# A change to a kernel

A Trainium2 kernel in Tile. Each change is traced through the code before it is run; then its result is given, and at the end why.

## The inputs

From the reference program:

~~~python
D_MODEL = 2048
BATCH = 1
SEQ = 256
DEPTH = 2
LRU_WIDTH = D_MODEL // 2
LRU_HEADS = 4
LRU_BLOCK = LRU_WIDTH // LRU_HEADS
CONV_WIDTH = 4
LRU_C = 8.0
HGRN_WIDTH = D_MODEL // 2
HGRN_EXPAND = 128
HGRN_HEADS = HGRN_WIDTH // HGRN_EXPAND
HGRN_HEAD_V = HGRN_WIDTH // HGRN_HEADS
HGRN_CHUNK = 64
ATTN_HEADS = 16
HEAD_DIM = D_MODEL // ATTN_HEADS
ROPE_DIM = HEAD_DIM // 4
ROPE_THETA = 500000.0
DILATED_GROUPS = ((128, 1), (512, 4), (2048, 16))
DSWA_BLOCK = 128
D_FF = 4 * D_MODEL
NORM_EPS = 1e-6
N_EVEN = (DEPTH + 1) // 2
N_ODD = DEPTH // 2
IN_SPLITS = (LRU_WIDTH, 2 * LRU_WIDTH, 2 * LRU_WIDTH + HGRN_WIDTH,
             2 * LRU_WIDTH + 2 * HGRN_WIDTH, 2 * LRU_WIDTH + 3 * HGRN_WIDTH)
IN_COLS = 2 * LRU_WIDTH + 4 * HGRN_WIDTH
kernel_name = 'hybrid_rglru_hgrn2_dilated_swa'
F32 = jnp.float32
~~~

The reference program's inputs, by name, type and shape:

~~~text
x: float32 [1, 256, 2048]
positions: int32 [1, 256]
norm_mix: float32 [2, 2048]
norm_mlp: float32 [2, 2048]
final_norm: float32 [2048]
rec_w_in: float32 [1, 2048, 6144]
rec_conv_w: float32 [1, 4, 1024]
rec_conv_b: float32 [1, 1024]
lru_w_a: float32 [1, 4, 256, 256]
lru_b_a: float32 [1, 1024]
lru_w_i: float32 [1, 4, 256, 256]
lru_b_i: float32 [1, 1024]
lru_lambda: float32 [1, 1024]
hgrn_lb_logits: float32 [3, 1024]
hgrn_g_norm: float32 [1, 1024]
rec_w_out: float32 [1, 2048, 2048]
attn_w_qkv: float32 [1, 2048, 6144]
attn_w_o: float32 [1, 2048, 2048]
mlp_w1: float32 [2, 2048, 8192]
mlp_w2: float32 [2, 8192, 2048]
~~~

## The kernel

This version passes the check below. Parts that the changes do not touch are left out, as marked.

~~~python
import math
from contextlib import ExitStack
import numpy as np
import concourse.bass as bass
import concourse.tile as tile
from concourse import mybir
from concourse._compat import with_exitstack
F32 = mybir.dt.float32
F32R = mybir.dt.float32r
BF16 = mybir.dt.bfloat16
I32 = mybir.dt.int32
I8 = mybir.dt.int8
AF = mybir.ActivationFunctionType
OP = mybir.AluOpType
AX = mybir.AxisListType
PSUM = bass.MemoryType.PSUM
P = 128
S = 256
D = 2048
KB = D // P
EPS = 1e-6
LEVELS = (1, 2, 4, 8, 16)
NLEV = len(LEVELS)
COLS = {}
# ... lines 25 to 30 left out
NCOL = _at
TC_ID, TC_LNC, TC_FREQ, TC_SIGN = 0, 128, 512, 513
NTAB = 514
@with_exitstack
def trunk_kernel(ctx, tc, x, xtok, cols, tab, masks, pos, fin, w_in, w_gate, w_out, w_qkv, w_o, w1, w2, out):
    nc = tc.nc
    pool = lambda name, bufs=1, **kw: ctx.enter_context(tc.tile_pool(name=name, bufs=bufs, **kw))
    cst = pool("cst")
    act = pool("act")
    wraw = pool("wraw", 3)
    whi = pool("whi", 3)
    wlo = pool("wlo", 3)
    tmp = pool("tmp", 2)
    mixers = ExitStack()
    pmm = pool("pmm", 3, space=PSUM)
    psc = pool("psc", 1, space=PSUM)
    stream = lambda: tc.high_priority(offset=PRIO)
    urgent = lambda: tc.high_priority(offset=URGENT)
    V, A, T = nc.vector, nc.scalar, nc.tensor
    xall = act.tile([P, KB * S], F32, name="xall")
    xin = xall.rearrange("p (k s) -> p k s", s=S)
    xres = xall.rearrange("p (j d) -> p j d", j=2)
    bufa = act.tile([P, KB, 2 * S], F32R, name="bufa")
    bufb = act.tile([P, KB, 2 * S], F32R, name="bufb")
    units = []
    made = {}
    order_of = lambda src: ORDERS[0 if src is w1 else 2 if src is w_o else 1]
    def plan2(src, i):
        for what, u in order_of(src):
            units.append((src, None if u is None else i + u, what, i))
    where = {"x": (w_in, lambda i: i, 1), "y": (w_in, lambda i: 8 + i, 1), "g": (w_gate, lambda i: i, 1),
             "v": (w_in, lambda i: 16 + 16 * i, 4), "h": (w_in, lambda i: 20 + i // 4 * 16 + i % 4 * 3, 3)}
    for step in ORDER.split():
        src, first, n = where[step[0]]
        units.extend((src, first(int(step[1])) + i) for i in range(n))
    units.extend((w_out, 4 * n + g) for n in range(4) for g in (2, 3, 0, 1))
    for layer in range(2):
        if layer:
            for v, heads in ((0, 24), (32, 8)):
                plan2(w_qkv, v)
                units.extend((w_qkv, v + 8 + i) for i in range(heads))
            plan2(w_o, 0)
            units.extend((w_o, 8 + i) for i in range(8))
        for q in range(4):
            for src in (w1, w2):
                for n in range(0, 4, 2):
                    plan2(src, layer * 64 + q * 16 + 4 * n)
    at = [0, 0]
    class Weights:
        def __init__(self, raw, step=2048):
            self.raw = raw
            self.hi = whi.tile([P, 2048], F32R, name="hi")
            self.lo = wlo.tile([P, 2048], F32R, name="lo")
            for at in range(0, 2048, step) if step else ():
                self.split(at, step)
        def split(self, at, n):
            h, l = self.part(at, n)
            w = self.raw[:, at:at + n]
            A.copy(h, w)
            V.tensor_tensor(l, w, h.bitcast(F32), OP.subtract)
        def part(self, at, n):
            return self.hi[:, at:at + n], self.lo[:, at:at + n]
    def fetch():
# ... lines 94 to 96 left out
        at[0] += 1
        src, i = units[u][:2]
        with stream():
            if len(units[u]) > 2:
                combine(u, *units[u])
                return
            r = wraw.tile([P, 2048], F32, name="raw")
            nc.sync.dma_start(r, src[i])
            made[u] = Weights(r, 1024)
    held = {}
    def combine(u, src, i, what, i0):
        def load(name, j, home=wraw):
            held[name] = home.tile([P, 2048], F32, name="raw" if home is wraw else name)
            nc.sync.dma_start(held[name], src[j])
        def add(to, x, y):
            V.tensor_tensor(held[to], held[x], held[y], OP.add)
        if what == "a":
            load("t1", i0 + 4, both)
            load("a", i)
            held["s"] = both.tile([P, 2048], F32, name="s")
            add("s", "a", "t1")
        elif what in ("n", "d"):
            load(what, i)
        ahead = units[u + 1][2:3] if u + 1 < len(units) else ()
        if ahead == ("t2",):
            load("c", i0 + 5)
            nc.gpsimd.dma_start(held["t1"], src[i0 + 5], accum_op=OP.add)
            add("s", "s", "c")
        made[u] = Weights(held[{"t1": "s", "t2": "s", "t3": "t1", "t4": "s"}.get(what, what)])
        if what == "c":
            nc.gpsimd.dma_start(held["s"], src[i0 + 1], accum_op=OP.add)
    def fetch_first():
        for u in range(4):
            at[0] += 1
            r = wraw.tile([P, 2048], F32, name="raw")
            src, i = units[u]
            n = (4, 2, 1, 1)[u]
            for m in range(n):
                ks = slice(4 * u + m * 4 // n, 4 * u + (m + 1) * 4 // n)
                ws = slice(m * 2048 // n, (m + 1) * 2048 // n)
                nc.sync.dma_start(xin[:, ks], x[:, ks])
                nc.sync.dma_start(r[:, ws], src[i][:, ws])
                if m == 0 and n > 1:
                    made[u] = Weights(r, 0)
                for k in range(ks.start, ks.stop):
                    split_to(bufa[:, k], xin[:, k], col("nmix0", k))
                if n > 1:
                    made[u].split(m * 2048 // n, 2048 // n)
                else:
                    made[u] = Weights(r, 1024)
    def unit(src, i):
        u = at[1]
        assert units[u][0] is src and units[u][1] in (None, i), (u, i)
        at[1] += 1
        if u + 2 >= at[0]:
            fetch()
        return made.pop(u)
    chain = []
    def mm(*args, **kw):
        chain[:] = [after(T.matmul(*args, **kw), chain)]
    def turn(out_, in_):
        chain[:] = [after(T.transpose(out_, in_, ident), chain)]
    later, turns = [], []
    def flush(due=None):
        todo = later[:due]
        del later[:due]
        for f in todo:
            f()
    def turn_some(age=2):
        for t in turns:
            t[0] += 1
        for _ in range(2):
            if turns and turns[0][0] >= age:
                turns.pop(0)[1]()
    def after(ins, names):
        ins = getattr(ins, "ins", ins)
        for n in names:
            tc.add_manual_dep(ins, n, NOSYNC, reason="order on one engine")
        return ins.name
    tables = {AF.Exp: 0, AF.Tanh: 0, AF.Sigmoid: 1, AF.Sqrt: 2, AF.Sin: 3}
    luts = {"kind": None, "now": [], "before": []}
    spare = cst.tile([P, 1], F32, name="spare")
    def lut(out_, in_, func, **kw):
        i = A.activation(out_, in_, func, **kw)
        if luts["kind"] != tables[func]:
            luts.update(kind=tables[func], before=luts["now"], now=[])
        luts["now"].append(after(i, luts["now"][:1] or luts["before"]))
    def cross(p, w, jobs, parts="hl"):
        for part in parts:
            for blk, mov, first, last in jobs:
                h, l = w.part(blk * P, P)
                if part == "h":
                    mm(p, h, mov, start=first, stop=False, skip_group_check=True)
                else:
                    mm(p[:, S:], l, mov[:, :S], start=False, stop=last, skip_group_check=True)
    def direct(p, w, jobs):
        p = p[:, :S]
        for blk, mov, first, last in jobs:
            h, l = w.part(blk * P, P)
            mm(p, h, mov[:, :S], start=first, stop=False)
            mm(p, h, mov[:, S:], start=False, stop=False)
            mm(p, l, mov[:, :S], start=False, stop=last)
    HA, XA, YA = direct, direct, direct
    def split_to(dst, src, gain=None):
        if gain is None:
            h, l = dst[..., :S], dst[..., S:]
            A.copy(h, src)
            V.tensor_tensor(l, src, h.bitcast(F32), OP.subtract)
        else:
            A.activation(dst[:, :S], src, AF.Copy, scale=gain)
            V.scalar_tensor_tensor(dst[:, S:], src, gain, dst[:, :S].bitcast(F32),
                                   op0=OP.mult, op1=OP.subtract)
    c_ = cst.tile([P, NCOL], F32, name="c_")
    col = lambda n, i=0, w=1: c_[:, COLS[n][0] + i:COLS[n][0] + i + w]
    ones = cst.tile([P, P], F32, name="ones")
    V.memset(ones, 1.0)
    lut(spare, ones[:, :1], AF.Exp)
    warm = psc.tile([P, P], F32, name="po", bufs=1)
    for _ in range(WARM):
        T.matmul(warm, ones, ones, start=True, stop=True)
    with tc.high_priority():
        nc.scalar.dma_start(c_, cols)
        fetch_first()
    tab_ = cst.tile([P, NTAB], F32, name="tab_")
    nc.sync.dma_start(tab_, tab)
    msk = cst.tile([P, NLEV, P], I8, name="msk")
    nc.sync.dma_start(msk, masks)
    ident = tab_[:, TC_ID:TC_ID + P]
    lnc = tab_[:, TC_LNC:TC_LNC + 384]
    epsc = cst.tile([P, 1], F32, name="epsc")
    V.memset(epsc, EPS)
    one = ones[:, :1]
    class FirstNorm:
        def __init__(self):
            self.ss, self.n = [], 0
        def add(self, blk):
            self.n += 1
            q = wk.tile([P, S], F32, name="t1", bufs=2)
            A.activation(q, blk, AF.Square)
            if self.n == 1:
                self.ss.append(wk.tile([P, S], F32, name="q", bufs=1))
                V.tensor_copy(self.ss[0], q)
            elif self.n < KB:
                V.tensor_tensor(self.ss[0], self.ss[0], q, OP.add)
            else:
                self.ss.append(q)
        def mean(self):
            p = psc.tile([P, 512], F32, name="pt", bufs=1)
            for j in range(2):
                for i, q in enumerate(self.ss):
                    T.matmul(p[:, 2 * j:2 * j + 1], q[:, j * P:j * P + P], one, start=i == 0, stop=i == 1)
            m = tmp.tile([P, 2], F32, name="nm2", bufs=2)
            V.tensor_scalar(m, p[:, 0:4:2], 1.0 / D, EPS, op0=OP.mult, op1=OP.add)
            return m
    class Norm:
        def __init__(self):
            self.ss = tmp.tile([P, 2, 4], F32, name="ss", bufs=2)
        def add(self, j, n):
            q = tmp.tile([P, S], F32, name="z").bitcast(BF16)
            A.activation(q, xres[:, j, n * 512:n * 512 + 512], AF.Square, accum_out=self.ss[:, j, n:n + 1])
        def mean(self):
            m = tmp.tile([P, 2], F32, name="nm2", bufs=2)
            V.tensor_reduce(m, self.ss, AX.X, OP.add)
            V.tensor_scalar(m, m, 1.0 / D, EPS, op0=OP.mult, op1=OP.add)
            return m
        def inv_mean(self):
            m = self.mean()
            V.reciprocal(m, m)
            return m
    def over_tokens(r, turn=lambda o, i: T.transpose(o, i, ident)):
        p = psc.tile([P, 512], F32, name="pt", bufs=1)
        for j in range(2):
            turn(p[:, j * P:j * P + P], r[:, j:j + 1].to_broadcast([P, P]))
        return p[:, :S]
    def rstd(nrm):
        r = tmp.tile([P, 2], F32, name="nr2", bufs=2)
        rsqrt(r, nrm.mean(), 2)
        return r
    def rsqrt(r, v, n):
        t = tmp.tile([P, n], F32, name=f"rs{n}", bufs=2)
        V.tensor_scalar(t.bitcast(I32), v.bitcast(I32), 1, None, op0=OP.logical_shift_right)
        V.tensor_scalar(r.bitcast(I32), t.bitcast(I32), -1.0, float(0x5F3759DF), op0=OP.mult, op1=OP.add)
        for _ in range(3):
            V.tensor_tensor(t, r, r, OP.mult)
            V.scalar_tensor_tensor(t, t, -0.5, v, op0=OP.mult, op1=OP.mult)
            V.scalar_tensor_tensor(r, t, 1.5, r, op0=OP.add, op1=OP.mult)
    def tokens(src, i0, mov, kgs=(0, 1, 2, 3), by_k=False):
        ks = PAIRED if src is w_o else range(KB)
        ps = [pmm.tile([P, 512], F32, name="p") for _ in range(2)]
        for g in kgs:
# ... lines 287 to 289 left out
            for j, i in order:
# ... lines 291 to 293 left out
                xl = mov[:, k, S + j * P:S + j * P + P]
                first, last = g == kgs[0] and i == 0, g == kgs[-1] and i == 3
                mm(ps[j], xh, h, start=first, stop=False)
                mm(ps[j], xh, l, start=False, stop=False)
# ... lines 298 to 300 left out
    def tokens_group(src, i0, rt=None, by_k=False, kgs=(0, 1, 2, 3)):
        ps = tokens(src, i0, bufa, kgs, by_k)
        v = vgs.tile([P, 2, 512], F32, name="vg")
        with urgent():
            for j in range(2):
                A.activation(v[:, j], ps[j], AF.Copy, scale=1.0 if rt is None else rt[:, j:j + 1])
        return v
    def project(src, i, mov, acc=None):
        w = unit(src, i)
        p = pmm.tile([P, 512], F32, name="p")
        jobs = [(k, mov[:, k], k == 0, k == KB - 1) for k in range(KB)]
        (acc or cross)(p, w, jobs)
        return p
    vgs = mixers.enter_context(tc.tile_pool(name="vgs", bufs=1))
    wk = mixers.enter_context(tc.tile_pool(name="wk", bufs=2))
# ... lines 316 to 319 left out
    rs = tmp.tile([P, S], F32, name="nr", bufs=1)
    A.copy(rs, over_tokens(rt))
    nc.sync.dma_start(xres, xtok)
    sp = cst.tile([P, 8], F32, name="sp")
    lam = col("lam", 0, 8)
    e1 = cst.tile([P, 8], F32, name="e1")
    e2 = cst.tile([P, 8], F32, name="e2")
    e3 = cst.tile([P, 8], F32, name="e3")
# ... lines 328 to 340 left out
    sp8 = cst.tile([P, 8], F32, name="sp8")
    V.tensor_scalar(sp8, sp, -8.0, None, op0=OP.mult)
    sp4 = cst.tile([P, 8], F32, name="sp4")
    V.tensor_scalar(sp4, sp, -4.0, None, op0=OP.mult)
    lb = cst.tile([P, 8], F32, name="lb")
    omlb = cst.tile([P, 8], F32, name="omlb")
    ex = cst.tile([P, 24], F32, name="ex")
# ... lines 348 to 358 left out
    def scaled(p, z, acc=None):
        with urgent():
            if acc is direct:
                V.tensor_tensor(z, p[:, :S], rs, OP.mult)
            else:
                t = wk.tile([P, S], F32, name="t1", bufs=2)
                A.copy(t, p[:, S:])
                V.tensor_tensor(z, p[:, :S], t, OP.add)
                V.tensor_tensor(z, z, rs, OP.mult)
    def normed(p, name, bufs=2, acc=None):
        z = wk.tile([P, S], F32, name=name, bufs=bufs)
        scaled(p, z, acc)
        return z
    def halves(t, c, second):
        return t.rearrange("p (n two c) -> p n two c", two=2, c=c)[:, :, int(second), :]
    def hgrn_v(i):
        v = tokens_group(w_in, 16 + i * 16, rt if i else None, by_k=not i)
        if not i:
            for j in range(2):
                A.activation(v[:, j], v[:, j], AF.Copy, scale=rt[:, j:j + 1])
        return v
    def hgrn(hd, vg):
        u0 = 16 + (hd // 4) * 16 + 4 + (hd % 4) * 3
        oml = omlb[:, hd:hd + 1]
        qk = wk.tile([P, 2 * S], F32, name="qk", bufs=3)
# ... lines 384 to 390 left out
        f = wk.tile([P, S], F32, name="f", bufs=3)
# ... lines 392 to 394 left out
        pd = psc.tile([P, 2, P], F32, name="pd", bufs=1)
# ... lines 396 to 398 left out
        st = wk.tile([P, 3, P], F32, name="st", bufs=3)
# ... lines 400 to 404 left out
        while c <= 128:
            pl = psc.tile([P, 2, 64], F32, name="pl", bufs=2)
            if c == 128:
                plf = pl.rearrange("p j c -> p (j c)")
                T.matmul(plf, kq[:, :P], qp[:, P:], start=True, stop=True)
                A.copy(st[:, 2], plf)
                break
            for j in range(2):
                js = slice(j * P, j * P + P)
                T.matmul(pl[:, j], kq[:, js], halves(qp[:, js], c, True), start=True, stop=True)
            if c <= 16:
                lv = LEVELS.index(c)
                V.copy_predicated(halves(stf, c, True), msk[:, lv].rearrange("p (n c) -> p n c", c=c),
                                  pl.rearrange("p j (n c) -> p (j n) c", c=c))
            elif c == 32:
                for n in range(2):
                    ps_ = slice(64 * n, 64 * n + 32)
                    A.copy(st[ps_, :2, 64 * n + 32:64 * n + 64], pl[ps_, :, 32 * n:32 * n + 32])
            else:
                A.copy(st[:64, :2, 64:], pl[:64])
            n = S // (2 * c)
            tt = tot.rearrange("p (n two) -> p n two", two=2)
# ... lines 427 to 431 left out
            nt = wk.tile([P, n], F32, name=f"tot{n}", bufs=2)
            V.tensor_tensor(nt, tt[:, :, 0], tt[:, :, 1], OP.mult)
            tot = nt
            c *= 2
        vs = slice((hd % 4) * P, (hd % 4) * P + P)
        po = psc.tile([P, 2, P], F32, name="po", bufs=1)
        T.matmul(po[:, 0], st[:, 0], vg[:, 0, vs], start=True, stop=True)
        T.matmul(po[:, 1], st[:, 2], vg[:, 0, vs], start=True, stop=False)
        T.matmul(po[:, 1], st[:, 1], vg[:, 1, vs], start=False, stop=True)
        o = wk.tile([P, 2, P], F32, name="ho", bufs=2)
        hs = wk.tile([P, 2], F32, name="hs", bufs=2)
        for j in range(2):
            A.activation(o[:, j], po[:, j], AF.Square, accum_out=hs[:, j:j + 1])
        V.tensor_scalar(hs, hs, 1.0 / P, EPS, op0=OP.mult, op1=OP.add)
        hr = wk.tile([P, 2], F32, name="hr", bufs=2)
        rsqrt(hr, hs, 2)
        for j in range(2):
            A.activation(o[:, j], po[:, j], AF.Copy, scale=hr[:, j:j + 1])
        pt = psc.tile([P, 2, P], F32, name="pt", bufs=1)
        for j in range(2):
            T.transpose(pt[:, j], o[:, j], ident)
        p = project(w_in, u0 + 2, bufa, HA)
        z = normed(p, "hz", 4, HA)
        g = wk.tile([P, S], F32, name="g", bufs=2)
        lut(g, z, AF.Sigmoid)
        V.scalar_tensor_tensor(g, z, col("gn", hd), g, op0=OP.mult, op1=OP.mult)
        V.tensor_tensor(g, pt.rearrange("p j c -> p (j c)"), g, OP.mult)
        split_to(bufb[:, 8 + hd], g)
    xc = wk.tile([P, 8, S], F32, name="xc", bufs=1)
    def lru_in(b):
        p = project(w_in, b, bufa, XA)
        xp = wk.tile([P, S + 4], F32, name="xp", bufs=1)
        V.memset(xp[:, :4], 0.0)
        scaled(p, xp[:, 4:], XA)
        A.activation(xc[:, b], xp[:, 4:], AF.Identity, bias=col("conv_b", b), scale=col("conv_w", 24 + b))
        for i in range(3):
            V.scalar_tensor_tensor(xc[:, b], xp[:, 1 + i:1 + i + S], col("conv_w", 8 * i + b), xc[:, b],
                                   op0=OP.mult, op1=OP.add)
        split_to(bufb[:, b], xc[:, b])
    def lru_gates(gp):
        w = unit(w_gate, gp)
        gr = wk.tile([P, 4, S], F32, name="gr", bufs=1)
        gi = wk.tile([P, 4, S], F32, name="gi", bufs=1)
        for m in range(4):
            b = 4 * gp + m
            for gate, (g, bname) in enumerate(((gr, "b_a"), (gi, "b_i"))):
                p = pmm.tile([P, 512], F32, name="p")
                direct(p, w, [(gate * 8 + 2 * m + k, bufb[:, (b // 2) * 2 + k], k == 0, k == 1)
                              for k in range(2)])
                with urgent():
                    lut(g[:, m], p[:, :S], AF.Sigmoid, bias=col(bname, b))
        for m in range(4):
# ... lines 484 to 494 left out
    def lru_out(b):
        p = project(w_in, 8 + b, bufa, YA)
        y = tmp.tile([P, S], F32, name="z")
        scaled(p, y, YA)
        q = wk.tile([P, S], F32, name="q", bufs=1)
        A.activation(q, y, AF.Square, scale=math.sqrt(0.044715))
        V.scalar_tensor_tensor(q, q, 1.0, y, op0=OP.add, op1=OP.mult)
        lut(q, q, AF.Sigmoid, scale=2.0 * math.sqrt(2.0 / math.pi))
        V.tensor_tensor(y, y, q, OP.mult)
        V.tensor_tensor(y, y, xc[:, b], OP.mult)
        split_to(bufb[:, b], y)
    vgroups = {}
    for step in ORDER.split():
        i = int(step[1])
        if step[0] == "v":
            vgroups[i] = hgrn_v(i)
        elif step[0] == "h":
            hgrn(i, vgroups[i // 4])
        else:
            {"x": lru_in, "y": lru_out, "g": lru_gates}[step[0]](i)
    mixers.close()
    pairs = ExitStack()
    def open_pairs(layer):
        pool_ = pairs.enter_context(tc.tile_pool(name=f"pair{layer}", bufs=1))
        return pool_, pool_.tile([P, 4, 2, 512], F32R, name="formh")
    def part_forms(f, k, m, at, src):
        hi, lo = (f[:, k:k + m, h].rearrange("p m (f c) -> p m f c", f=4)[:, :, at] for h in range(2))
        A.copy(hi, src)
        V.tensor_tensor(lo, src, hi.bitcast(F32), OP.subtract)
    def combos(s1, s2, s3, s4, a11, a21, a12, a22):
        V.tensor_tensor(s1, a21, a22, OP.subtract)
        V.tensor_tensor(s3, a11, a21, OP.subtract)
        V.tensor_tensor(s2, s1, a11, OP.subtract)
        V.tensor_tensor(s4, a12, s2, OP.add)
    both = ctx.enter_context(tc.tile_pool(name="both", bufs=1))
    formx = both.tile([P, 4, 2, 512], F32R, name="formx")
    pair, formh = open_pairs(0)
    def add_res(ps, n, nrm, scale=None):
        at = slice(n * 512, n * 512 + 512)
        with urgent():
            for j in range(2):
                V.scalar_tensor_tensor(xres[:, j, at], ps[j], 1.0 if scale is None else scale[:, j:j + 1],
                                       xres[:, j, at], op0=OP.mult, op1=OP.add)
                if nrm:
                    nrm.add(j, n)
    def to_features(n, gname, forms=None):
        def work(half):
            k = 4 * n + 2 * half
            with urgent():
                p = psc.tile([P, 2, S], F32, name="pl", bufs=2)
                for j in range(2):
                    for i in range(2):
                        turn(p[:, i, j * P:j * P + P], xres[:, j, (k + i) * P:(k + i) * P + P])
                if forms is None:
                    for i in range(2):
                        split_to(bufa[:, k + i], p[:, i], col(gname, k + i))
                    return
                z = pair.tile([P, 2, 2, P], F32, name="y4" if half else "y21")
                for i in range(2):
                    A.activation(z[:, i], p[:, i].rearrange("p (j c) -> p j c", j=2), AF.Copy, scale=col(gname, k + i))
                split_to(bufa[:, k:k + 2], z.rearrange("p i j c -> p i (j c)"))
                a11, a21, a12, a22 = (z[:, i, j] for i in range(2) for j in range(2))
                combos(a22, a11, a21, a12, a11, a21, a12, a22)
                part_forms(forms, k // 2, 1, slice(0, 4), z.rearrange("p i j (one c) -> p one (i j) c", one=1))
        turns.extend([-half if forms else 0, lambda half=half: work(half)] for half in range(2))
    def out_project(src, gname, kgs, ns=range(4), nrm=None):
        nrm = nrm or Norm()
        for n in ns:
            add_res(tokens(src, 4 * n, bufb, kgs), n, nrm)
            to_features(n, gname, formx if n < 2 else None)
        return nrm
    nrm = out_project(w_out, "nmlp0", (2, 3, 0, 1))
    def blocks(src, i0, n0, mov, forms, events, final):
        plain = lambda j, k: (mov[:, k, j * P:j * P + P], mov[:, k, S + j * P:S + j * P + P])
        form = lambda f, k: (forms[:, k, 0, f * P:f * P + P], forms[:, k, 1, f * P:f * P + P])
        side = {"a": lambda i: plain(0, 2 * i), "d": lambda i: plain(0, 2 * i + 1), "t4": lambda i: plain(1, 2 * i + 1),
                "t1": lambda i: form(3, i), "t2": lambda i: form(0, i), "t3": lambda i: form(1, i),
                "c": lambda i: form(2, i)}
        alpha, delta, gamma = (pmm.tile([P, 512], F32, name="p") for _ in range(3))
        beta = psc.tile([P, 512], F32, name="pt" if src is w_qkv and i0 else "po" if n0 else "pd", bufs=1)
        bank = {"a": beta, "t1": psc.tile([P, 512], F32, name="po", bufs=1) if src is w_o else alpha, "t2": beta, "c": alpha, "t3": beta, "d": gamma, "t4": beta}
        sums = {(0, 0): gamma, (0, 1): beta, (1, 0): alpha, (1, 1): delta}
        opened = []
        def times(bank, w, get):
            for i in range(4):
                h, l = w.part(i * 512, 512)
                xh, xl = get(i)
                mm(bank, xh, h, start=not any(b is bank for b in opened), stop=False, skip_group_check=True)
                opened.append(bank)
                mm(bank, xh, l, start=False, stop=False, skip_group_check=True)
                mm(bank, xl, h, start=False, stop=i == 3, skip_group_check=True)
        plains, done = [0, 0], []
        for what, u in order_of(src):
            w = unit(src, None if u is None else i0 + 4 * n0 + u)
            due = len(later)
            done.append(what)
            if what != "n":
                times(bank[what], w, side[what])
                if what in events:
                    events[what](bank[what])
                elif what == "c" and plains[1] == 2:
                    final(1, 0, alpha)
            else:
                n, g = divmod(u, 4)
                plains[n] += 1
                for j in (1, 0) if n else (0, 1):
                    times(sums[n, j], w, lambda i, j=j, g=g: plain(j, 4 * g + i))
                    if plains[n] == 2 and (n, j, "c" in done) != (1, 0, False):
                        final(n, j, sums[n, j])
                flush(due)
            turn_some()
    def to_h(n, tiles):
        def work():
            ps = []
            for y in tiles:
                ps.append(psc.tile([P, 4, P], F32, name="pl", bufs=2))
                for i in range(4):
                    turn(ps[-1][:, i], y[:, i * P:i * P + P])
            with urgent():
                for j, p in enumerate(ps):
                    h = bufb[:, 4 * n:4 * n + 4, j * P:j * P + P]
                    A.copy(h, p)
                    V.tensor_tensor(bufb[:, 4 * n:4 * n + 4, S + j * P:S + j * P + P], p, h.bitcast(F32), OP.subtract)
                if n < 2:
# ... lines 619 to 624 left out
                    for v, at in ((z, slice(1, 4, 2)), (t, slice(0, 4, 2))):
                        part_forms(formh, 2 * n, 2, at, v.rearrange("p (m two) c -> p m two c", two=2))
        later.append(work)
    def first(i0, n0):
        keep, tiles = {}, {}
        def hold(name, copy, bufs=1):
            def event(bank):
                with urgent():
                    keep[name] = pair.tile([P, 512], F32, name=name, bufs=bufs)
                    copy(keep[name], bank)
            return event
        def relu2(n, j, y, src):
            A.activation(y, src, AF.Relu)
            A.activation(y, y, AF.Square)
            tiles[n, j] = y
            if (n, 1 - j) in tiles:
                to_h(n0 + n, (tiles[n, 0], tiles[n, 1]))
        def u3(bank):
            with urgent():
                y = keep["y4"]
                V.tensor_tensor(y, y, bank, OP.subtract)
                V.tensor_tensor(y, keep["delta"], y, OP.add)
                relu2(1, 1, y, y)
        def final(n, j, bank):
            with urgent():
                if (n, j) == (1, 1):
                    keep["delta"] = bank
                elif (n, j) == (0, 1):
                    y = pair.tile([P, 512], F32, name="y21")
                    relu2(0, 1, y, bank)
                else:
                    y = keep["y2" if n else "y1"]
                    V.tensor_tensor(y, bank, y, OP.subtract if n else OP.add)
                    relu2(n, j, y, y)
        blocks(w1, i0, n0, bufa, formx, {"a": hold("y1", A.copy, 2), "t1": hold("y4", V.tensor_copy), "t2": hold("y2", A.copy),
                                             "t3": u3}, final)
    def second(i0, n0, nrm, r2, r2n, done, gains=None, src=w2, forms=None):
        def to_x(bank, j, n, r, last):
            at = slice(n * 512, n * 512 + 512)
            with urgent():
                V.scalar_tensor_tensor(xres[:, j, at], bank, r if isinstance(r, float) else r[:, j:j + 1],
                                       xres[:, j, at], op0=OP.mult, op1=OP.add)
                if nrm and last:
                    nrm.add(j, n)
        def e5(bank):
            to_x(bank, 1, n0 + 1, r2, False)
            if src is w_o:
                to_x(bank, 0, n0 + 1, r2, False)
        def u2(bank):
            to_x(bank, 0, n0 + 1, r2n, False)
            if gains:
                gains()
        def u3(bank):
            to_x(bank, 1, n0 + 1, r2n, True)
            done(n0 + 1)
        blocks(src, i0, n0, bufb, forms or formh,
               {"a": lambda b: to_x(b, 0, n0, r2, False), "t1": e5, "t2": u2, "t3": u3},
               lambda n, j, b: to_x(b, j, n0 + n, r2, (n, j) != (1, 1)))
        done(n0)
    def mlp(layer, nrm, nxt, gname):
        fing = []
        def gains():
            for n, name in enumerate(("y1", "y1", "y2", "y4")):
                fing.append(pair.tile([P, 512], F32, name=name, bufs=2 if n < 2 else 1))
                nc.gpsimd.dma_start(fing[n], bass.AP(tensor=fin.tensor, offset=fin.offset + 512 * n,
                                                     ap=[[0, P], [1, 512]]))
        r2 = nrm.inv_mean()
        r2n = tmp.tile([P, 2], F32, name="r2n", bufs=2)
        V.tensor_scalar(r2n, r2, -1.0, None, op0=OP.mult)
        if not gname:
            lut(spare, epsc, AF.Sqrt)
        for q in range(4):
            ends = nxt if q == 3 else None
            def done(n):
                if ends is None:
                    return
                if gname:
                    to_features(n, gname, formx if n < 2 else None)
                elif n != LAST:
                    def gain(n=n, at=slice(n * 512, n * 512 + 512)):
                        for j in range(2):
                            V.tensor_tensor(xres[:, j, at], xres[:, j, at], fing[n], OP.mult)
                    if n < 2:
                        turns.append([-3, gain])
                    else:
                        with urgent():
                            gain()
            for n in (0, 2):
                first(layer * 64 + q * 16, n)
            for n in (0, 2):
                second(layer * 64 + q * 16, n, ends, r2, r2n, done, gains if ends and not gname and not n else None)
        return fing
    nx1 = Norm()
    mlp(0, nrm, nx1, "nmix1")
    pairs.close()
    vgs = mixers.enter_context(tc.tile_pool(name="vgs1", bufs=1))
    wk = mixers.enter_context(tc.tile_pool(name="wk2", bufs=2))
    angles = {}
    swap = [(i + 16) % 32 for i in range(32)]
    def rotary():
        ppi = wk.tile([32, S], I32, name="ra", bufs=2)
        nc.gpsimd.dma_start(ppi, bass.AP(tensor=pos.tensor, offset=pos.offset, ap=[[0, 32], [1, S]]))
        ang = wk.tile([32, S], F32, name="rb", bufs=2)
        cosT = wk.tile([32, S], F32, name="cosT", bufs=1)
        sinT = wk.tile([32, S], F32, name="sinT", bufs=1)
        after(V.tensor_copy(ang, ppi), lastv)
        V.tensor_scalar(ang, ang, tab_[:32, TC_FREQ:TC_FREQ + 1], None, op0=OP.mult)
        MAGIC = 12582912.0
        V.tensor_scalar(cosT, ang, 1.0 / (2.0 * math.pi), None, op0=OP.mult)
        V.tensor_scalar(cosT, cosT, MAGIC, None, op0=OP.add)
        V.tensor_scalar(cosT, cosT, MAGIC, None, op0=OP.subtract)
        rest = 2.0 * math.pi
        for bits in (5, 13, 21, None):
            part = rest if bits is None else math.floor(rest * 2.0 ** bits) / 2.0 ** bits
            rest -= part
            V.scalar_tensor_tensor(ang, cosT, -part, ang, op0=OP.mult, op1=OP.add)
        PI = float(np.nextafter(np.float32(math.pi), np.float32(0)))
        V.tensor_scalar(cosT, ang, math.pi / 2, None, op0=OP.add)
        V.tensor_scalar(sinT, cosT, math.pi, -2.0 * math.pi, op0=OP.is_gt, op1=OP.mult)
        V.tensor_tensor(cosT, cosT, sinT, OP.add)
        V.tensor_scalar(cosT, cosT, PI, -PI, op0=OP.min, op1=OP.max)
        V.tensor_scalar(sinT, ang, PI, -PI, op0=OP.min, op1=OP.max)
        lut(cosT, cosT, AF.Sin)
        lut(sinT, sinT, AF.Sin)
        V.tensor_scalar(sinT, sinT, tab_[:32, TC_SIGN:TC_SIGN + 1], None, op0=OP.mult)
        angles.update(cos=cosT, sin=sinT)
    def rope(t):
        a = wk.tile([32, S], F32, name="ra", bufs=2)
        b = wk.tile([32, S], F32, name="rb", bufs=2)
        V.stream_shuffle(a, t[:32], swap)
        V.tensor_tensor(b, t[:32], angles["cos"], OP.mult)
        V.tensor_tensor(a, a, angles["sin"], OP.mult)
        V.tensor_tensor(t[:32], a, b, OP.add)
    def scores(u0):
        p = project(w_qkv, u0, bufa)
        q = normed(p, "hz", 3)
        rope(q)
        p = project(w_qkv, u0 + 1, bufa)
        k = normed(p, "hz", 3)
        rope(k)
        ps_ = psc.tile([P, 384], F32, name="pl", bufs=2)
        T.matmul(ps_[:, :P], q[:, :P], k[:, :P], start=True, stop=True)
        T.matmul(ps_[:, P:], q[:, P:], k, start=True, stop=True)
        s = wk.tile([P, 384], F32, name="as", bufs=2)
        V.scalar_tensor_tensor(s, ps_, P ** -0.5, lnc, op0=OP.mult, op1=OP.add)
        nm = wk.tile([P, 2], F32, name="nm", bufs=2)
        ll = wk.tile([P, 2], F32, name="ll", bufs=2)
        for j, sl in enumerate((slice(0, P), slice(P, 384))):
            V.tensor_reduce(nm[:, j:j + 1], s[:, sl], AX.X, OP.max, negate=True)
            lut(s[:, sl], s[:, sl], AF.Exp, bias=nm[:, j:j + 1], accum_out=ll[:, j:j + 1])
        V.reciprocal(ll, ll)
        for j, sl in enumerate((slice(0, P), slice(P, 384))):
            V.tensor_scalar(s[:, sl], s[:, sl], ll[:, j:j + 1], None, op0=OP.mult)
        pt = psc.tile([P, 384], F32, name="pd", bufs=1)
        for j in range(3):
            T.transpose(pt[:, j * P:j * P + P], s[:, j * P:j * P + P], ident)
        st = wk.tile([P, 384], F32, name="pT", bufs=4)
        A.copy(st, pt)
        return st
    def mix(hd, st, vg, bank="po", bufs=1):
        vs = slice((hd % 8) * P, (hd % 8) * P + P)
        po = psc.tile([P, S], F32, name=bank, bufs=bufs)
        T.matmul(po, vg[:, 0, vs], st[:, :S], start=True, stop=False, skip_group_check=True)
        T.matmul(po[:, P:], vg[:, 1, vs], st[:, S:], start=False, stop=True, skip_group_check=True)
        split_to(bufb[:, hd], po)
    with urgent():
        rt = rstd(nx1)
    lastv = []
    def values(i0):
        v = vgs.tile([P, 2, 2, 512], F32, name="vg")
        def hold(n, j, copy):
            def event(bank):
                with urgent():
                    copy(v[:, j, n], bank)
            return event
        def add(n, j, *args, scale=True):
            with urgent():
                lastv[:] = [after(V.tensor_tensor(v[:, j, n], *args), [])]
                if scale:
                    A.activation(v[:, j, n], v[:, j, n], AF.Copy, scale=rt[:, j:j + 1])
        def final(n, j, bank):
            if (n, j) == (0, 1):
                with urgent():
                    A.activation(v[:, j, n], bank, AF.Copy, scale=rt[:, j:j + 1])
            elif (n, j) == (1, 0):
                add(n, j, bank, v[:, j, n], OP.subtract)
            else:
                add(n, j, bank, v[:, j, n], OP.add, scale=not n)
        def u3(bank):
            add(1, 1, v[:, 1, 1], bank, OP.subtract)
        blocks(w_qkv, i0, 0, bufa, formx,
               {"a": hold(0, 0, A.copy), "t1": hold(1, 1, V.tensor_copy), "t2": hold(1, 0, A.copy), "t3": u3}, final)
        return v.rearrange("p j n c -> p j (n c)")
    vg = values(0)
    rs = tmp.tile([P, S], F32, name="nr", bufs=1)
    with urgent():
        A.copy(rs, over_tokens(rt, turn))
    rotary()
    for hd in range(8):
        mix(hd, scores(8 + 2 * hd), vg)
    pend = [scores(24 + 2 * i) for i in range(4)]
    vg = values(32)
    for i, bank in enumerate((("po", 1), ("pd", 1), ("pl", 2), ("pl", 2))):
        mix(8 + i, pend[i], vg, *bank)
    z = both.tile([P, 2048], F32, name="s").rearrange("p (m i j c) -> p m i j c", m=4, i=2, j=2)
    def mixed_forms(m):
        zm, b = z[:, m], bufb[:, 2 * m:2 * m + 2].bitcast(F32)
        V.tensor_tensor(zm.rearrange("p i j c -> p i (j c)"), b[..., :S], b[..., S:], OP.add)
        a11, a21, a12, a22 = (zm[:, i, j] for i in range(2) for j in range(2))
        combos(a22, a11, a21, a12, a11, a21, a12, a22)
        part_forms(formx, m, 1, slice(0, 4), zm.rearrange("p i j (one c) -> p one (i j) c", one=1))
    for i in range(4):
        mix(12 + i, scores(40 + 2 * i), vg)
        mixed_forms(i)
    mixers.close()
    pair, formh = open_pairs(1)
    nrm = Norm()
    second(0, 0, nrm, 1.0, -1.0, lambda n: to_features(n, "nmlp1", formx), src=w_o, forms=formx)
    out_project(w_o, "nmlp1", (0, 1, 2, 3), (2, 3), nrm)
    fnorm = Norm()
    fing = mlp(1, nrm, fnorm, None)
    done = [n for n in range(4) if n != LAST]
    roots, sums2, rr = [], [], []
    with urgent():
        for j in range(2):
            m = tmp.tile([P, 1], F32, name="fm", bufs=2)
            r = tmp.tile([P, 1], F32, name="fr", bufs=2)
            t = tmp.tile([P, 1], F32, name="ft", bufs=2)
            ss = fnorm.ss[:, j]
            V.tensor_tensor(m, ss[:, done[0]:done[0] + 1], ss[:, done[1]:done[1] + 1], OP.add)
            V.tensor_tensor(m, m, ss[:, done[2]:done[2] + 1], OP.add)
            V.tensor_scalar(m, m, 1.0 / D, EPS, op0=OP.mult, op1=OP.add)
            i = V.scalar_tensor_tensor(m, ss[:, LAST:LAST + 1], 1.0 / D, m, op0=OP.mult, op1=OP.add)
            sums2.append(getattr(i, "ins", i).name)
            i = A.activation(t, m, AF.Sqrt)
            roots.append(getattr(i, "ins", i).name)
            V.reciprocal(r, t)
            V.tensor_tensor(t, r, r, OP.mult)
            V.scalar_tensor_tensor(t, t, -0.5, m, op0=OP.mult, op1=OP.mult)
            V.scalar_tensor_tensor(r, t, 1.5, r, op0=OP.add, op1=OP.mult)
            rr.append(r)
        for j in range(2):
            for n, e in ((0, A), (LAST, V), (1, A if j else V), (3, V if j else A)):
                at = slice(n * 512, n * 512 + 512)
                x_ = xres[:, j, at]
                if n == LAST:
                    V.scalar_tensor_tensor(x_, x_, rr[j], fing[n], op0=OP.mult, op1=OP.mult)
                elif e is A:
                    i = A.activation(x_, x_, AF.Copy, scale=rr[j])
                    if n == 3:
# ... lines 875 to 879 left out
            for h in range(2):
                at = slice(h * 1024, h * 1024 + 1024)
                (nc.scalar if j and not h else nc.sync).dma_start(out[:, j, at], xres[:, j, at])
    pairs.close()
LAST = 2
PRIO = 150
URGENT = 400
ORDER = "v0 h0 x0 h1 x1 h2 x2 h3 x3 v1 h4 x4 h5 x5 h6 x6 h7 x7 g0 y0 y1 y2 y3 g1 y4 y5 y6 y7"
WARM = 12
LINE = 64
SCRATCH = 4096
_A = (("a", 0), ("t1", 4))
_B = (("t2", 5), ("c", None))
_C = (("t3", None), ("d", 1), ("n", 2), ("t4", None), ("n", 3))
ORDERS = (_A + (("n", 6),) + _B + (("n", 7),) + _C, _A + (("n", 7),) + _B + (("n", 6),) + _C,
          (("n", 6),) + _A + (("n", 7),) + _B + _C)
NOSYNC = mybir.DependencyInfo(mybir.DependencyClass.NoSync, mybir.DependencyReason.DATA)
def _tables():
    ident = np.eye(P, dtype=np.float32)
    q = np.arange(S)[:, None]
    k = np.arange(S)[None, :]
    d = q - k
    c = ((d >= 0) & (d <= 128)).astype(np.int32) + ((d >= 0) & (d % 4 == 0)) + ((d >= 0) & (d % 16 == 0))
    lnc = np.where(c > 0, np.log(np.maximum(c, 1)), -1e30).astype(np.float32)
    half = 16
    e = np.arange(half, dtype=np.float32) * np.float32(2.0 / 32)
    freq = (np.float32(1.0) / np.power(np.float32(500000.0), e, dtype=np.float32)).astype(np.float32)
    tab = np.zeros((P, NTAB), np.float32)
    tab[:, :P] = ident
    tab[:, TC_LNC:TC_LNC + P] = lnc[:P, :P]
    tab[:, TC_LNC + P:TC_LNC + 384] = lnc[P:]
    tab[:32, TC_FREQ] = np.tile(freq, 2)
    tab[:32, TC_SIGN] = np.repeat(np.array([-1.0, 1.0], np.float32), half)
    masks = np.zeros((P, NLEV, P), np.int8)
    s = np.arange(P)[:, None]
    for lv, c_ in enumerate(LEVELS):
        col = np.arange(64)[None, :]
        m = (s // (2 * c_) == col // c_) & (s % (2 * c_) < c_)
        masks[:, lv, :64] = m
        masks[:, lv, 64:] = m
    return tab, masks
PAIRED = (0, 2, 4, 6, 1, 3, 5, 7) + tuple(range(8, KB))
def _layout(a):
    n = np.asarray
    blk = lambda w, nb=P: n(w).reshape(w.shape[0] // P, P, w.shape[1] // nb, nb)
    def feat(w):
        return blk(w).transpose(2, 1, 0, 3).reshape(w.shape[1] // P, P, -1)
    def toks(w, order=range(KB)):
        b = n(w).reshape(KB, P, -1)[list(order)].reshape(4, 4, P, w.shape[1] // 512, 512)
        return b.transpose(3, 0, 2, 1, 4).reshape(-1, P, 2048)
    colv = lambda v: n(v).reshape(-1, P).T
    cols = [colv(a["norm_mix"][0]), colv(a["norm_mix"][1]), colv(a["norm_mlp"][0]), colv(a["norm_mlp"][1]),
            colv(a["rec_conv_w"][0]), colv(a["rec_conv_b"][0]), colv(a["lru_b_a"][0]),
# ... lines 933 to 939 left out
    for g in range(2):
        w_in.append(fv[4 * g:4 * g + 4])
        for h in range(4 * g, 4 * g + 4):
            w_in += [fq[h:h + 1], fq[8 + h:9 + h], fg[h:h + 1]]
    def gate(w):
        return n(w).reshape(2, 2, 2, P, 2, P).transpose(0, 3, 1, 4, 2, 5).reshape(2, P, 8, P)
# ... lines 946 to 949 left out
    w_qkv = [v_[:8], *qk[:24], v_[8:], *qk[24:]]
    w1 = np.concatenate([toks(n(w)[:, q * 2048:q * 2048 + 2048], PAIRED) for w in a["mlp_w1"] for q in range(4)])
    w2 = np.concatenate([toks(n(w)[q * 2048:q * 2048 + 2048], PAIRED) for w in a["mlp_w2"] for q in range(4)])
    tab, masks = _tables()
    c = np.ascontiguousarray
    return {
# ... lines 956 to 961 left out
        "w_in": c(np.concatenate(w_in)), "w_gate": c(w_gate), "w_out": c(toks(n(a["rec_w_out"][0]))),
        "w_qkv": c(np.concatenate(w_qkv)), "w_o": c(toks(n(a["attn_w_o"][0]), PAIRED)),
        "w1": w1, "w2": w2,
    }
def kernel(**inputs):
    import concourse.bacc as bacc
    from concourse.bass_utils import run_bass_kernel_spmd
    inputs = {k: np.asarray(v) for k, v in inputs.items()}
    nc = bacc.Bacc("TRN2", target_bir_lowering=False, num_devices=1, dynamic_dma_scratch_size=SCRATCH)
    arrays, args = {}, []
    for name, a in _layout(inputs).items():
        arrays[f"in_{name}"] = a
        args.append(nc.dram_tensor(f"in_{name}", a.shape, mybir.dt.from_np(a.dtype), kind="ExternalInput").ap())
    args.append(nc.dram_tensor("out_0", (P, 2, D), F32, kind="ExternalOutput").ap())
    with tile.TileContext(nc, schedule_with_timeline_sim=True) as tc:
        trunk_kernel(tc, *args)
    r = run_bass_kernel_spmd(nc, [arrays], core_ids=[0])
# ... lines 979 to 981 left out
~~~

## The check

Each version is built for the chip and then run in the instruction-level simulator with its race detector on. The run must end, and the outputs must be finite and agree with the reference within bounds. A version can fail by a data race, a semaphore race, a deadlock, NaN or inf, wrong values, a read of memory that it has not written, or a refusal by the build. The simulator fills memory that was never written with NaN and refuses most reads of bytes that still belong to an earlier tile. Tile gives a tile its slot at its first write; tiles of one tag take their slots in the order in which the code first writes them, while other ready work may be reordered; a deadlock over slots is found when the kernel is built. The race detector takes semaphore waits and drains, with what follows from them, as order. Queue order serves between TensorE's matmuls and transposes, except in the row-tile case below; on another engine it does not order a compute instruction's write after an earlier compute instruction's read, whatever the distance. It also counts as data races, when nothing orders them, two engines on one PSUM bank and 32-partition quadrant, reads included; two matmuls from different row tiles of one tiling mode into one bank and quadrant; and two Pool instructions in which different Q7 cores both read or both write the same 16 partitions, the cores being counted from each operand's start partition. A wait on an engine's compute instruction covers its earlier compute instructions. Most reads of SBUF or PSUM bytes last written under another tensor's name are refused, padding included.

## Change 1, to the kernel above

~~~diff
--- before.py
+++ after.py
@@ -54,7 +54,7 @@
     bufb = act.tile([P, KB, 2 * S], F32R, name="bufb")
     units = []
     made = {}
-    order_of = lambda src: ORDERS[0 if src is w1 else 2 if src is w_o else 1]
+    order_of = lambda src: ORDERS[0 if src in (w1, w_o) else 1]
     def plan2(src, i):
         for what, u in order_of(src):
             units.append((src, None if u is None else i + u, what, i))
@@ -103,7 +103,7 @@
             r = wraw.tile([P, 2048], F32, name="raw")
             nc.sync.dma_start(r, src[i])
             made[u] = Weights(r, 1024)
-    held = {}
+    held, waiting = {}, []
     def combine(u, src, i, what, i0):
         def load(name, j, home=wraw):
             held[name] = home.tile([P, 2048], F32, name="raw" if home is wraw else name)
@@ -117,12 +117,19 @@
             add("s", "a", "t1")
         elif what in ("n", "d"):
             load(what, i)
+        def make(step=2048):
+            made[u] = Weights(held[{"t1": "s", "t2": "s", "t3": "t1", "t4": "s"}.get(what, what)], step)
         ahead = units[u + 1][2:3] if u + 1 < len(units) else ()
         if ahead == ("t2",):
             load("c", i0 + 5)
             nc.gpsimd.dma_start(held["t1"], src[i0 + 5], accum_op=OP.add)
+            if src is not w1:
+                make()
             add("s", "s", "c")
-        made[u] = Weights(held[{"t1": "s", "t2": "s", "t3": "t1", "t4": "s"}.get(what, what)])
+        if src is w1 or ahead != ("t2",):
+            make(2048 if src is w1 or what != "t2" else 0)
+        if src is not w1 and what == "t2":
+            waiting.append(made[u])
         if what == "c":
             nc.gpsimd.dma_start(held["s"], src[i0 + 1], accum_op=OP.add)
     def fetch_first():
@@ -572,7 +579,7 @@
                 "c": lambda i: form(2, i)}
         alpha, delta, gamma = (pmm.tile([P, 512], F32, name="p") for _ in range(3))
         beta = psc.tile([P, 512], F32, name="pt" if src is w_qkv and i0 else "po" if n0 else "pd", bufs=1)
-        bank = {"a": beta, "t1": psc.tile([P, 512], F32, name="po", bufs=1) if src is w_o else alpha, "t2": beta, "c": alpha, "t3": beta, "d": gamma, "t4": beta}
+        bank = {"a": beta, "t1": alpha, "t2": beta, "c": alpha, "t3": beta, "d": gamma, "t4": beta}
         sums = {(0, 0): gamma, (0, 1): beta, (1, 0): alpha, (1, 1): delta}
         opened = []
         def times(bank, w, get):
@@ -583,23 +590,23 @@
                 opened.append(bank)
                 mm(bank, xh, l, start=False, stop=False, skip_group_check=True)
                 mm(bank, xl, h, start=False, stop=i == 3, skip_group_check=True)
-        plains, done = [0, 0], []
+        plains = [0, 0]
         for what, u in order_of(src):
             w = unit(src, None if u is None else i0 + 4 * n0 + u)
             due = len(later)
-            done.append(what)
             if what != "n":
                 times(bank[what], w, side[what])
                 if what in events:
                     events[what](bank[what])
-                elif what == "c" and plains[1] == 2:
-                    final(1, 0, alpha)
+                if what == "t1" and waiting:
+                    with stream():
+                        waiting.pop().split(0, 2048)
             else:
                 n, g = divmod(u, 4)
                 plains[n] += 1
                 for j in (1, 0) if n else (0, 1):
                     times(sums[n, j], w, lambda i, j=j, g=g: plain(j, 4 * g + i))
-                    if plains[n] == 2 and (n, j, "c" in done) != (1, 0, False):
+                    if plains[n] == 2:
                         final(n, j, sums[n, j])
                 flush(due)
             turn_some()
@@ -666,10 +673,6 @@
                                        xres[:, j, at], op0=OP.mult, op1=OP.add)
                 if nrm and last:
                     nrm.add(j, n)
-        def e5(bank):
-            to_x(bank, 1, n0 + 1, r2, False)
-            if src is w_o:
-                to_x(bank, 0, n0 + 1, r2, False)
         def u2(bank):
             to_x(bank, 0, n0 + 1, r2n, False)
             if gains:
@@ -678,7 +681,8 @@
             to_x(bank, 1, n0 + 1, r2n, True)
             done(n0 + 1)
         blocks(src, i0, n0, bufb, forms or formh,
-               {"a": lambda b: to_x(b, 0, n0, r2, False), "t1": e5, "t2": u2, "t3": u3},
+               {"a": lambda b: to_x(b, 0, n0, r2, False), "t1": lambda b: to_x(b, 1, n0 + 1, r2, False),
+                "t2": u2, "t3": u3},
                lambda n, j, b: to_x(b, j, n0 + n, r2, (n, j) != (1, 1)))
         done(n0)
     def mlp(layer, nrm, nxt, gname):
@@ -775,17 +779,19 @@
         V.reciprocal(ll, ll)
         for j, sl in enumerate((slice(0, P), slice(P, 384))):
             V.tensor_scalar(s[:, sl], s[:, sl], ll[:, j:j + 1], None, op0=OP.mult)
-        pt = psc.tile([P, 384], F32, name="pd", bufs=1)
+        return s
+    def turned(s, turn=lambda o, i: T.transpose(o, i, ident), bank="pd"):
+        pt = psc.tile([P, 384], F32, name=bank, bufs=1)
         for j in range(3):
-            T.transpose(pt[:, j * P:j * P + P], s[:, j * P:j * P + P], ident)
+            turn(pt[:, j * P:j * P + P], s[:, j * P:j * P + P])
         st = wk.tile([P, 384], F32, name="pT", bufs=4)
         A.copy(st, pt)
         return st
-    def mix(hd, st, vg, bank="po", bufs=1):
+    def mix(hd, st, vg, bank="po", bufs=1, mm=T.matmul):
         vs = slice((hd % 8) * P, (hd % 8) * P + P)
         po = psc.tile([P, S], F32, name=bank, bufs=bufs)
-        T.matmul(po, vg[:, 0, vs], st[:, :S], start=True, stop=False, skip_group_check=True)
-        T.matmul(po[:, P:], vg[:, 1, vs], st[:, S:], start=False, stop=True, skip_group_check=True)
+        mm(po, vg[:, 0, vs], st[:, :S], start=True, stop=False, skip_group_check=True)
+        mm(po[:, P:], vg[:, 1, vs], st[:, S:], start=False, stop=True, skip_group_check=True)
         split_to(bufb[:, hd], po)
     with urgent():
         rt = rstd(nx1)
@@ -821,8 +827,8 @@
         A.copy(rs, over_tokens(rt, turn))
     rotary()
     for hd in range(8):
-        mix(hd, scores(8 + 2 * hd), vg)
-    pend = [scores(24 + 2 * i) for i in range(4)]
+        mix(hd, turned(scores(8 + 2 * hd)), vg)
+    pend = [turned(scores(24 + 2 * i)) for i in range(4)]
     vg = values(32)
     for i, bank in enumerate((("po", 1), ("pd", 1), ("pl", 2), ("pl", 2))):
         mix(8 + i, pend[i], vg, *bank)
@@ -833,11 +839,18 @@
         a11, a21, a12, a22 = (zm[:, i, j] for i in range(2) for j in range(2))
         combos(a22, a11, a21, a12, a11, a21, a12, a22)
         part_forms(formx, m, 1, slice(0, 4), zm.rearrange("p i j (one c) -> p one (i j) c", one=1))
-    for i in range(4):
-        mix(12 + i, scores(40 + 2 * i), vg)
+    for i in range(3):
+        mix(12 + i, turned(scores(40 + 2 * i)), vg)
         mixed_forms(i)
-    mixers.close()
-    pair, formh = open_pairs(1)
+        if i == 2:
+            mixed_forms(3)
+    last = scores(46)
+    def last_mix(st):
+        nonlocal pair, formh
+        mix(15, st, vg, mm=mm)
+        mixers.close()
+        pair, formh = open_pairs(1)
+    turns.append([0, lambda: turns.insert(0, [0, lambda st=turned(last, turn, "pt"): last_mix(st)])])
     nrm = Norm()
     second(0, 0, nrm, 1.0, -1.0, lambda n: to_features(n, "nmlp1", formx), src=w_o, forms=formx)
     out_project(w_o, "nmlp1", (0, 1, 2, 3), (2, 3), nrm)
@@ -891,8 +904,7 @@
 _A = (("a", 0), ("t1", 4))
 _B = (("t2", 5), ("c", None))
 _C = (("t3", None), ("d", 1), ("n", 2), ("t4", None), ("n", 3))
-ORDERS = (_A + (("n", 6),) + _B + (("n", 7),) + _C, _A + (("n", 7),) + _B + (("n", 6),) + _C,
-          (("n", 6),) + _A + (("n", 7),) + _B + _C)
+ORDERS = (_A + (("n", 6),) + _B + (("n", 7),) + _C, _A + (("n", 7),) + _B + (("n", 6),) + _C)
 NOSYNC = mybir.DependencyInfo(mybir.DependencyClass.NoSync, mybir.DependencyReason.DATA)
 def _tables():
     ident = np.eye(P, dtype=np.float32)
~~~

### Trace

1. The diff, in order.
 - `order_of`: `w_o` moves from `ORDERS[2]` to `ORDERS[0]`, for both `plan2` and `blocks`.
 - `held, waiting`: a new list.
 - `combine`: a `make` helper. For sources other than `w1`, the unit before "t2" is made before `add("s","s","c")`. "t2" itself gets `Weights(..., 0)` and goes to `waiting`. Tags `hi`, `lo`, `raw`, `s`, `t1`.
 - `blocks`: "t1" of `w_o` uses `alpha` instead of a `po` bank. After "t1" `waiting.pop().split(0, 2048)` runs. The special cases for `final(1,0)` go.
 - `second`: `e5` becomes one `to_x` into (n0+1, 1).
 - `scores` returns `s`; `turned` does transposes and the copy (`pd` or `pt`, tag `pT`); `mix` takes an `mm`.
 - Tail: `mixed_forms(3)` moves before `scores(46)`. Head 15 is finished from `turns`, which also closes `mixers` and opens pair1.
 - `ORDERS[2]` is removed.

2. Prefetch distance. `fetch_first` leaves `at[0]=4`. `unit` fetches when `u + 2 >= at[0]`: u=0 gives 2>=4, no; u=1 gives 3>=4, no; u=2 gives 4>=4, fetch 4; u=3 fetches 5. From then on using u fetches u+2. The middle of `fetch` is left out; the printed `at[0] += 1` and `units[u]` carry the count.

3. Is the unsplit "t2" always filled before its matmuls? In both orders the start is a, t1, n, t2. Using t1 (index v) fetches v+2, which is t2, so `waiting` holds exactly that object. Then `times(bank["t1"], ...)` runs, and `if what == "t1" and waiting` splits it over 0..2048. The read comes two units later, at v+2. For `w1`, `make(2048)` splits at once and nothing is appended. After the pop the list is empty, so no stale entry reaches the next block.

4. Slots of `hi`/`lo` (3 each). First writes go: n's split (fetched at a), t2's split (after t1's matmuls), then c's split (fetched at n). The order of code writes is unchanged in sequence. t2 takes the slot of "a", whose last reads are in `times` of a, already issued. Nothing waits backwards.

5. Does `held["s"]` change between t2's creation and its late split? Writers of `s`: `add("s","a","t1")` at a, `add("s","s","c")` at n's fetch, and the accumulating DMA at `what == "c"`. c is fetched inside `unit(n)`, which comes after the split in program order, so the split reads a+t1+c and the DMA is the later writer. The Trainium skill says that an accumulating DMA beside another access must be kept apart by a wait; Tile generates that for tracked tiles, and here both accesses name the same tile.

6. `make()` before `add` for n: it uses `held["n"]`, loaded just above. For u with `ahead == ("t2",)` and src not `w1`, the second `if` is false, so there is one `Weights` per unit. For all the others the second `if` is true. No `made[u]` is missing.

7. `blocks` for `w_o` under `ORDERS[0]`: a, t1, n6, t2, c, n7, t3, d, n2, t4, n3. `alpha` gets t1 (start), n6, c, n7. The old form added t1 separately to (1,0) and (1,1). The new one adds it to (1,1) by the t1 event, and to (1,0) through `alpha` in `final(1,0)` at n7. The sums agree. `final` fires at `plains[1] == 2`, with c already in: for `ORDERS[1]`, n7, t2, c, n6 has it too. `delta` = n6+n7, `beta` = a, +t2, +t3, +t4, `gamma` = d, n2, n3. Each bank starts once through `opened`.

8. Norm flags: (1,0) receives u2 at t2, then the last add at n7 with `last` True. (1,1) receives t1, final at n7 (False), u3 (True). (0,0) and (0,1) end at n3. Every square is taken after the last addition.

9. Index check: `plan2(w_o, 0)` and `blocks` use the same list, so the `unit` assertion gives 6 against 0+6, and "c" None. `n6` reads bufb 8..11, `n7` reads 12..15.

10. Is bufb[:,15] written before n7? `turns` is drained by the eleven `turn_some` calls of `values(0)`, since nothing there or after it, up to this entry, appends to it. The entry starts at 0: after a it is 1, after t1 it is 2, popped. The lambda evaluates the default `turned(last, turn, "pt")` and inserts age 0 at the front. The second trip sees 0 and stops. After n6 it is 1; after t2 it is 2, and `last_mix(st)` runs. c and n7 follow. So `split_to(bufb[:, 15], po)` precedes n7 in program order and Tile makes n7 wait. Of the units issued before it, a reads even k below 8, t1 and t2 read `formx`, and n6 reads 8..11; none needs 15.

11. `mixed_forms(3)` reads bufb 6,7, written by `mix(6)` and `mix(7)` long before. Does the `s` slot work, with `z` in it? `unit(46)` fetches w_o's "a", which allocates a new `s`. All writes and reads of `z` are now issued before `scores(46)`, so the release of `z` depends on nothing later. `formx` m=3 is filled before t1 reads it.

12. PSUM banks: beta of this block is `pd`; its prior user is head 14's `turned`, released by `A.copy`. `pt` was last beta of `values(32)`, whose reads are done. `po` is free now that t1 no longer takes it, and its prior user is mix(14). pmm has three slots for alpha, delta and gamma, and `last_mix` takes none. `[P,384]` fp32 is 1536 bytes, inside one 2 KiB bank.

13. Can the chain deadlock? The transposes are chained after t1's matmuls and wait for the softmax of `last`. That softmax needs `pl` from unchained matmuls over q and k, whose projections are earlier in the chain. n6 waits on transposes, not the reverse. The mix matmuls wait for `A.copy(st, pt)`, which needs only a `pT` slot; the holders there are consumed by earlier mixes. No cycle.

14. Pools: `mixers.close()` comes after the last use of `vg`, `st` and `last`. Does anything use `pair` or `formh` before that? `forms or formh` has `formx`, and `to_features` bodies enter `turns` from `done(1)` at t3, after t2's `turn_some`. `nonlocal pair, formh` binds names already assigned in `trunk_kernel`, and `to_features` reads `pair` when run. The pair1 tiles wait for the wk2 tiles' accessors, all earlier in program order. The pools and their tags, `bufs` and largest tiles are unchanged, so there is no space growth.

15. `formx` rewrite: `done(n0+1)` at t3 queues turns that write `formx`; its readers t1, t2, c and t3 are all issued by then.

16. Operands: the transposes take fp32 SBUF and the fp32 `ident` into PSUM, and `mix` runs with the same operands through the chained `mm`, which forwards `skip_group_check`. All K are 128, so there is one row tile.

17. Weighing: no fault found. The riskiest new access is n7's read of bufb[:,15] after the deferred head, closed by the age count in `turn_some` (`turns[0][0] >= age`) that runs `last_mix` after t2. Next is the late split of t2, closed by `u + 2 >= at[0]`. The forecast is that the version passes.

Verdict before the run: it passes the check (chance of passing: 88 in 100).

### Result

The version passed the check.

## Why change 1 passed

A near version deadlocked:

~~~text
DeadlockException: Deadlock detected!
Tile t1_12547 (needed by I-12548, InstDMACopy from kernel.py::110) is waiting for a slot of tag 't1' (without tag= or offset=, a tile's tag is its name) of pool 'both' (bufs=1); all of that tag's slots are held by t1_11862.
Tile pd_12023 (needed by I-12024, InstMatmult from kernel.py::165) is waiting for a slot of tag 'pd' (without tag= or offset=, a tile's tag is its name) of pool 'psc' (bufs=1); all of that tag's slots are held by pd_11982.
[cut]
~~~

From that version to this one:

~~~diff
--- before.py
+++ after.py
@@ -781,6 +781,6 @@
             V.tensor_scalar(s[:, sl], s[:, sl], ll[:, j:j + 1], None, op0=OP.mult)
         return s
-    def turned(s, turn=lambda o, i: T.transpose(o, i, ident)):
-        pt = psc.tile([P, 384], F32, name="pd", bufs=1)
+    def turned(s, turn=lambda o, i: T.transpose(o, i, ident), bank="pd"):
+        pt = psc.tile([P, 384], F32, name=bank, bufs=1)
         for j in range(3):
             turn(pt[:, j * P:j * P + P], s[:, j * P:j * P + P])
@@ -851,5 +851,5 @@
         mixers.close()
         pair, formh = open_pairs(1)
-    turns.append([0, lambda: turns.insert(0, [0, lambda st=turned(last, turn): last_mix(st)])])
+    turns.append([0, lambda: turns.insert(0, [0, lambda st=turned(last, turn, "pt"): last_mix(st)])])
     nrm = Norm()
     second(0, 0, nrm, 1.0, -1.0, lambda n: to_features(n, "nmlp1", formx), src=w_o, forms=formx)
~~~

The place most likely to break is the deferred `turned` for the last head. It runs from `turns` after "t1" of the `w_o` block. By then `beta` holds the only `pd` slot: `src is w_o` and `n0` is 0, so the name falls to "pd". It stays in use through t2, t3, t4 and the plain products n2 and n3, up to `final(0, 1)`.

`turn` and `mm` share `chain`, so every later matmul of the block is ordered behind the transposes. A transpose tile in `pd` would wait for `beta`, while `beta` would wait for matmuls behind those transposes. The call `turned(last, turn, "pt")` breaks the cycle. `pt` last served as `beta` of `values(32)`, whose readers do not depend on the deferred transposes.

The near version hard-coded `name="pd"`. Its message shows `pd_12023`, needed by an `InstMatmult`, waiting on `pd_11982`. These are likely the transpose tile and `beta`. The wait of `t1_12547` on `t1_11862` is likely a consequence, since the prefetch is stuck behind the stalled block. The deciding rule, one slot per tag with `bufs=1`, is in the message; the cycle comes from the code.

On a chip. No chip run of this version is shown, and a pass in the simulator leaves that open.

The trace in hindsight. The forecast was right. Steps 12 and 13 decide it: 12 puts `beta` in `pd` and finds `pt` free, and 13 finds no cycle in the chain. Neither says that the transposes would deadlock in `pd`, the risk that the near version shows, and step 17 ranks bufb[:,15] first instead.

Step 7 is false in "`beta` = a, +t2, +t3, +t4": `sums` maps (0, 1) to `beta`, so n2 and n3 also accumulate there, six products in all. That keeps `pd` held until n3.

The counts in steps 2, 9, 10 and 11 recount correctly, including eleven units per block. The pass settles the doubts about the late split of t2 and the deferred head for the checker. Step 2 notes left-out lines of `fetch`.

To carry over. When work is deferred into a block whose matmuls share one order chain, check each single-slot PSUM tag it allocates against the accumulators the block still holds open: a slot released only by matmuls later in that chain is a deadlock.
